# A change to a kernel

A Trainium2 kernel in raw Bass. Each change is traced through the code before it is run; then its result is given, and at the end why.

## The inputs

From the reference program:

~~~python
D_MODEL = 1024
BATCH = 1
SEQ = 128
DEPTH = 2
DEC_BATCH = 1
DEC_SEQ = 512
PAST_LEN = 128
GRID_W = 64
HEAD_DIM = 64
MLA_HEADS = 6
MLA_Q_LORA = 256
MLA_KV_LORA = 128
MLA_NOPE = 64
MLA_ROPE = 32
MLA_V = 64
NA_HEADS = 4
NA_WIN_ROWS = 8
NA_WIN_COLS = 16
GQA_HEADS = 6
GQA_KV_HEADS = 2
MIX_W = MLA_HEADS * MLA_V + NA_HEADS * HEAD_DIM + GQA_HEADS * HEAD_DIM
D_FF = -(-8 * D_MODEL // (3 * 256)) * 256
ROPE_THETA = 10000.0
Q_BLOCK = 128
EPS = 1e-6
NEG_INF = -1e30
OFF_CKV = MLA_Q_LORA
OFF_KROPE = OFF_CKV + MLA_KV_LORA
OFF_NA = OFF_KROPE + MLA_ROPE
OFF_GQA = OFF_NA + 3 * NA_HEADS * HEAD_DIM
OFF_GK = OFF_GQA + GQA_HEADS * HEAD_DIM
OFF_GV = OFF_GK + GQA_KV_HEADS * HEAD_DIM
IN_COLS = OFF_GV + GQA_KV_HEADS * HEAD_DIM
kernel_name = 'hybrid_mla_natten_gqa_diffusion_step'
~~~

The reference program's inputs, by name, type and shape:

~~~text
x_prompt: float32 [1, 128, 1024]
x_sample: float32 [1, 512, 1024]
cache_mla_ckv: float32 [1, 2, 128, 128]
cache_mla_krope: float32 [1, 2, 128, 32]
cache_na_k: float32 [1, 2, 128, 4, 64]
cache_na_v: float32 [1, 2, 128, 4, 64]
cache_gqa_k: float32 [1, 2, 128, 2, 64]
cache_gqa_v: float32 [1, 2, 128, 2, 64]
c: float32 [1, 1024]
c_ctx: float32 [1024]
w_ada: float32 [2, 1024, 6144]
b_ada: float32 [2, 6144]
norm_mix_g: float32 [2, 1024]
norm_ffn_g: float32 [2, 1024]
w_in: float32 [2, 1024, 1824]
mla_q_norm_g: float32 [2, 256]
mla_kv_norm_g: float32 [2, 128]
w_q_up: float32 [2, 256, 576]
w_kv_up: float32 [2, 128, 768]
na_rpb: float32 [2, 4, 15, 31]
gqa_q_norm_g: float32 [2, 64]
gqa_k_norm_g: float32 [2, 64]
w_out: float32 [2, 1024, 1024]
w_gate: float32 [2, 1024, 2816]
w_up: float32 [2, 1024, 2816]
w_down: float32 [2, 2816, 1024]
final_norm_g: float32 [1024]
~~~

## The kernel

This version passes the check below. Parts that the changes do not touch are left out, as marked.

~~~python
from contextlib import ExitStack
import concourse.bass as bass
from concourse import mybir
F32 = mybir.dt.float32
F32R = mybir.dt.float32r
ALU = mybir.AluOpType
ACT = mybir.ActivationFunctionType
AX = mybir.AxisListType
P = 128
DM = 1024
KD = DM // P
LAT, CTX, T = 512, 128, 640
HALF = T // 2
NT = T // P
DEPTH = 2
# ... lines 16 to 18 left out
G_K = OFF_G + 384
G_V = OFF_G + 512
OFF_NA = G_V + 128
NA_Q, NA_K, NA_V = OFF_NA, OFF_NA + 256, OFF_NA + 512
IN_COLS = OFF_NA + 768
G_CHUNKS = 4
IC = 6
ICW = IN_COLS // IC
QW = 576
FB = 2816 // 256
NADA = 48
ADA1 = 16
# ... lines 31 to 38 stand in the diff
KEYS = 768
WIN = 713
MLA_SCALE = 96.0 ** -0.5
HD_SCALE = 0.125
HEADS = [("na", h) for h in range(4)] + [("mla", h) for h in range(6)] + [("gqa", h) for h in range(6)]
PAIR_TILE = [3, 4, 0, 1, 2, 5, 6, 7]
NH = len(HEADS)
NP = NH // 2
UNITS = 5 * NH
TS = 5 * NH + NP
NA_M = [(0, 1), (0, 2), (1, 3), (2, 3)]
NA_OFF = [0, 256, 640, 1024]
# ... lines 51 to 57 left out
    kind, h = HEADS[g]
    return (h // 3, h % 3 == 0) if kind == "gqa" else (g % 2, True)
def prep_steps(g):
    kind, h = HEADS[g]
# ... lines 62 to 67 left out
def schedule():
    def before_bank7(g):
        steps = [("BM", g)] if HEADS[g][0] == "na" else []
        return steps + [("C", g)]
    slots = 5 * NH + 7
    extra = [[] for _ in range(2 * slots)]
    def spread(steps, first, count):
        for n, st in enumerate(steps):
            extra[2 * first + n * 2 * count // len(steps)].append(st)
# ... lines 77 to 123 left out
    return HEADS[2 * pair][0]
def v_at(pair):
    return pair if pair < 2 else pair - 3
def last_t_of(g):
    return T_AT[("T", g, 4)]
def build(nc, a, out):
    ctx = ExitStack()
    with ctx:
        def sem(name):
            return ctx.enter_context(nc.semaphore(name))
        def sb(name, shape, dt=F32, scope=ctx):
            return scope.enter_context(nc.sbuf_tensor(name, shape, dt))
# ... lines 136 to 141 stand in the diff
        coef = sb("coef", [P, 2, KD, 2])
        rstd = sb("rstd", [P, T])
        rms5 = sb("rms5", [P, NT])
        rstd5 = sb("rstd5", [P, NT])
        eps = sb("eps", [P, 1])
        warm = sb("warm", [P, 1])
        b_ada = sb("b_ada", [P, DEPTH, NADA])
        norm_g = sb("norm_g", [P, DEPTH, 2, KD])
        fin_g = sb("fin_g", [P, KD])
        qn_g = sb("qn_g", [P, DEPTH, 2])
        kv_g = sb("kv_g", [P, P])
        g8 = sb("g8", [P, 512])
# ... lines 154 to 185 left out
        silu_c = sb("silu_c", [P, 2, DM], F32, s2)
# ... lines 187 to 218 left out
        silu_f = sb("silu_f", [P, 2, DM], F32, s5)
# ... lines 220 to 228 left out
        ps = ctx.enter_context(nc.psum_tensor("ps", [P, 8, 512], F32))
# ... lines 230 to 233 left out
        cond_in = sem("cond_in")
# ... lines 235 to 238 left out
        silu_done = sem("silu_done")
# ... lines 240 to 267 left out
        cstat_rms = sem("cstat_rms")
        c_norm = sem("c_norm")
        cT_ps = sem("cT_ps")
        cT_hi = sem("cT_hi")
        cT_ready = sem("cT_ready")
        gsq = sem("gsq")
        gstat = sem("gstat")
        qm_ps = sem("qm_ps")
        qm_done = sem("qm_done")
        q_roped = sem("q_roped")
        g_norm = sem("g_norm")
        g_roped = sem("g_roped")
# ... lines 280 to 285 stand in the diff
        misc_hi = sem("misc_hi")
        misc_done = sem("misc_done")
        kc_hi = sem("kc_hi")
        v_hi = sem("v_hi")
        v_ready = sem("v_ready")
        s_ready = sem("s_ready")
        biased = sem("biased")
        max_ready = sem("max_ready")
        exp_done = sem("exp_done")
        rinv_ready = sem("rinv_ready")
        p_ready = sem("p_ready")
        pT_ps = sem("pT_ps")
# ... lines 298 to 320 left out
        dots = sem("dots")
# ... lines 322 to 332 left out
        def v_slots(pair, q, t0, n):
            v = V[:, pair % 2, q, t0:t0 + n, :]
            return bass.AP(tensor=v.tensor, offset=v.offset, ap=[list(v.ap[0]), [192, n], [128, 2], [1, 64]])
        def v_sources(g, q):
            kind, h = HEADS[g]
            pair = g // 2
            res = []
            for slot in range(2):
                c0 = NA_V + 64 * (h + slot) if kind == "na" else G_V + 64 * ((h + slot) // 3)
                cc = 64 * (h + slot) if kind == "na" else 64 * ((h + slot) // 3)
                cache = vc_na if kind == "na" else vc_g
                d0 = 128 * slot
                res.append((V[:, pair % 2, q, 0:NT, d0:d0 + 64], z[:, 0:NT, c0:c0 + 64], V[:, pair % 2, 0, 0:NT, d0:d0 + 64]))
                res.append((V[:, pair % 2, q, 5, d0:d0 + 64], cache[:, cc:cc + 64], V[:, pair % 2, 0, 5, d0:d0 + 64]))
            return res
# ... lines 348 to 353 stand in the diff
            slot = n % ring
            if slot < 2:
                where = ada_w[:, slot]
            elif l:
                where = ada_wf[:, slot - 2]
            elif slot < RING2:
                where = ada_wq[:, slot - 2]
            else:
                where = ada_w1[:, slot - RING2]
            return where, ada_in[slot], 16 * (len(slot_users(l, t)) + 1), dot_at(l, t)
        def dot_at(l, t):
            return l * NADA + t - BY_PE
        def slot_users(l, t):
            slot = ring_of(l, t)[1] % ring_of(l, t)[0]
            tiles = [(m, u) for m in range(l + 1) for u in range(0 if m else BY_PE, t if m == l else NADA)]
# ... lines 369 to 371 left out
        def in_flight(u, lag):
            return ([u - lag] if u >= lag else []) + (list(range(UNITS - lag, UNITS)) if u == UNITS - 1 else [])
# ... lines 374 to 377 left out
        def norm_unit(po, l, u):
# ... lines 379 to 382 left out
            elif kind == "na":
# ... lines 384 to 386 left out
            po.wait_ge(rinv_ready, l * UNITS + u + 1)
            po.tensor_scalar(t, t, rinv[:, u:u + 1], 1.0, ALU.mult, ALU.mult).then_inc(p_ready, 1)
        @block.sync
        def _(sp):
            def ada_load(l, t):
                dst, arrived, _, _ = ada_slot(l, t)
                before = slot_users(l, t)
                if before:
                    m, u = before[-1]
                    sp.wait_ge(dots, 2 * dot_at(m, u) + 2)
                sp.dma_start(dst, a["w_adaT"][l, t * P:(t + 1) * P, :]).then_inc(arrived, 16)
# ... lines 398 to 402 left out
            for l in range(DEPTH):
                if l == 0:
                    sp.dma_start(silu_c[:], a["cond"].unsqueeze(0).broadcast_to([P, 2, DM])).then_inc(cond_in, 16)
                    sp.dma_start(silu_k[:], a["condT"]).then_inc(cond_k_in, 16)
                    for t in FIRST:
                        ada_load(l, t)
# ... lines 409 to 423 left out
                    sp.dma_start(kc_na[64 * r:64 * r + 64], a["na_kT"][l]).then_inc(small_in, 16)
                    sp.dma_start(kc_g[64 * r:64 * r + 64], a["g_kT"][l]).then_inc(small_in, 16)
                sp.dma_start(kc_mla[:], a["ckvT"][l]).then_inc(small_in, 16)
                sp.dma_start(kc_pe[64:96, :], a["krT"][l]).then_inc(small_in, 16)
                sp.dma_start(vc_na[:], a["na_v"][l]).then_inc(small_in, 16)
                sp.dma_start(vc_g[:], a["g_v"][l]).then_inc(small_in, 16)
                for c in range(1, IC):
                    if c + 1 < IC:
                        wi_load(l, c + 1)
                    if c == 1:
                        sp.dma_start(wq_raw[:], a["w_q_up"][l].rearrange("(k p) n -> p k n", p=P)).then_inc(wq_in, 16)
                    if l == 0:
# ... lines 436 to 442 stand in the diff
                for name, c0, w in (("o_kr", OFF_KR, 32), ("o_nak", NA_K, 256), ("o_nav", NA_V, 256), ("o_gv", G_V, P)):
                    sp.dma_start(out[name][l], z[:, tile, c0:c0 + w]).then_inc(kv_out, 16)
                sp.wait_ge(c_norm, l * NT + NT)
                sp.dma_start(out["o_ckv"][l], z[:, tile, OFF_CKV:OFF_KR]).then_inc(norm_out, 16)
                for s in SCHED:
                    if s[0] == "GZ" and s[1] == NT - 1:
                        sp.wait_ge(g_norm, l * NT + NT)
                        sp.dma_start(out["o_gk"][l], z[:, tile, G_K:G_V]).then_inc(norm_out, 16)
                sp.wait_ge(misc_done, l * NM + NM)
                sp.wait_ge(v_ready, l * NV + NV)
                sp.wait_ge(kv_out, l * 64 + 64)
                sp.wait_ge(norm_out, l * 32 + 32)
                for o in range(KD):
                    if o >= 2:
                        sp.wait_ge(wo_ready, l * KD + o - 1)
                    sp.dma_start(wo_raw[:, o % 2], a["w_out"][l, :, o * P:(o + 1) * P]
                                 .rearrange("(k p) n -> p k n", p=P)).then_inc(wo_in[o % 2], 16)
                    if o == 1:
                        sp.wait_ge(o_ready, l * 2 * NP + 2 * NP)
                        sp.dma_start(gw_raw[:, 0], a["w_gate"][l, :, 0:256].rearrange("(k p) n -> p k n", p=P)).then_inc(gw_in, 16)
                        sp.dma_start(gw_raw[:, 1], a["w_up"][l, :, 0:256].rearrange("(k p) n -> p k n", p=P)).then_inc(gw_in, 16)
# ... lines 464 to 469 stand in the diff
                        ada_load(l + 1, t)
                for b in range(1, FB):
                    sp.wait_ge(gate_ready, 2 * (l * FB + b))
                    sp.wait_ge(up_ready, 2 * (l * FB + b))
                    sp.dma_start(gw_raw[:, 0], a["w_gate"][l, :, b * 256:(b + 1) * 256].rearrange("(k p) n -> p k n", p=P)).then_inc(gw_in, 16)
                    sp.dma_start(gw_raw[:, 1], a["w_up"][l, :, b * 256:(b + 1) * 256].rearrange("(k p) n -> p k n", p=P)).then_inc(gw_in, 16)
                    sp.wait_ge(dw_ready, l * FB + b)
                    sp.dma_start(dw_raw[:], a["w_down"][l, b * 256:(b + 1) * 256, :].rearrange("(j p) n -> p j n", p=P)).then_inc(dw_in, 16)
                    if l + 1 < DEPTH:
                        for t in AHEAD[b]:
                            ada_load(l + 1, t)
            for k in range(KD):
# ... lines 482 to 484 left out
            sp.wait_ge(kv_out, DEPTH * 64)
            sp.wait_ge(norm_out, DEPTH * 32)
        @block.tensor
        def _(pe):
            def split_mm(dst, lh, ll, rh, rl, start, stop):
                pe.matmul(dst, lh, rh, start=start, stop=False, skip_group_check=True)
                pe.matmul(dst, lh, rl, start=False, stop=False, skip_group_check=True)
                return pe.matmul(dst, ll, rh, start=False, stop=stop, skip_group_check=True)
            def token_sums(n, tile, first, last):
                bank = NORM_BANK[n]
                for t in range(NT):
                    m = pe.matmul(ps[:, bank, 2 * t:2 * t + 2], tile[:, t * P:(t + 1) * P], ones[:, 0:2],
                                  start=first and t == 0, stop=last, skip_group_check=True)
                return m
            def spread_rstd(n):
                pe.wait_ge(rstd5_ready, n + 1)
                for t in range(NT):
                    m = pe.matmul(ps[:, 6 + t // 4, (t % 4) * P:(t % 4 + 1) * P], rstd5[:, t:t + 1].broadcast_to([P, P]), ident[:],
                                  start=True, stop=True, skip_group_check=True)
                m.then_inc(rstd_ready, 1)
            def end_norm(n):
                pe.wait_ge(acc_pool, n // 2 * (KD - 3))
                pe.wait_ge(x_done, n // 2 * XD)
                token_sums(n, rstd, True, False)
                for k in (KD - 2, KD - 1):
                    pe.wait_ge(sq_ready, n * KD + k + 1)
# ... lines 511 to 516 stand in the diff
                pe.wait_ge(done, l * per_layer + n)
            def misc_step(l, what, g):
                kind, h = HEADS[g]
                take7(l)
                settled(pe, passed_pe)
                if what in ("Qa", "Qb"):
                    if kind == "mla" and g == 4:
                        pe.wait_ge(q_roped, 8 * l + 8)
                    if kind == "gqa" and what == "Qa" and h == 0:
                        pe.wait_ge(g_roped, l * 4 + 4)
                        settled(pe, passed_pe)
                if what == "Qa" or (what == "Ka" and kind != "mla") or what in ("Qb", "QKb"):
                    ts_ = range(4) if what in ("Qa", "Ka") else [4]
                    for t in ts_:
# ... lines 531 to 535 left out
                        else:
                            qc = (NA_Q if kind == "na" else OFF_G) + 64 * h
                            kc = NA_K + 64 * h if kind == "na" else G_K + 64 * (h // 3)
# ... lines 539 to 566 left out
            def ada_natural(pair):
                pe.wait_ge(ada_n_in[pair], 16)
                for t in range(2 * pair, 2 * pair + 2):
                    for k in range(KD):
                        m = pe.matmul(ps[:, 3, 2 * t:2 * t + 2], ada_n[:, pair, k, (t % 2) * P:(t % 2 + 1) * P], silu_k[:, k],
                                      start=t == 0 and k == 0, stop=k == KD - 1, skip_group_check=True)
                m.then_inc(ada_n_ps, 1)
            pe.wait_ge(ones_set, 1)
            for l in range(DEPTH):
# ... lines 576 to 604 left out
                            pe.wait_ge(z_done, l * IC * NT + n - 5)
                        for k in range(KD):
                            m = split_mm(ps[:, n % 6, 0:ICW], hT[:, k, 0, t * P:(t + 1) * P], hT[:, k, 1, t * P:(t + 1) * P],
                                         wi[:, c % 2, 0, k, :], wi[:, c % 2, 1, k, :], k == 0, k == KD - 1)
                        m.then_inc(z_ps, 1)
                pe.wait_ge(z_done, l * IC * NT + IC * NT)
                pe.wait_ge(const_in, 16 * 7)
                prev7[0] = (ada_done, 2, 2)
                misc_step(l, "Ka", 0)
                pe.wait_ge(c_norm, l * NT + NT)
                for e in range(3):
                    for t in range(4):
# ... lines 617 to 627 stand in the diff
                    t, j = n // 2, n % 2
                    if n >= 3:
                        pe.wait_ge(qm_done, l * 2 * NT + n - 2)
                    for e in range(2):
                        m = split_mm(ps[:, 4 + n % 3, 0:288], cqT[:, e, 0, t * P:(t + 1) * P], cqT[:, e, 1, t * P:(t + 1) * P],
                                     wq[:, e, 0, j * 288:(j + 1) * 288], wq[:, e, 1, j * 288:(j + 1) * 288], e == 0, e == 1)
                    m.then_inc(qm_ps, 1)
                pe.wait_ge(qm_done, l * 2 * NT + 2 * NT)
                pending = []
                def flush(keep):
                    while len(pending) > keep:
                        pending.pop(0)()
                for s in SCHED:
                    if s[0] == "S":
                        _, g, i = s
# ... lines 643 to 652 left out
                        elif kind == "na":
                            m0, m1 = NA_M[i]
                            w = (m1 - m0 + 1) * P
                            parts = [(bk, 0, w, m0 * P), (bk, w, P, LAT)]
                        else:
                            parts = [(bk, 0, HALF, 0), (bk + 1, 0, HALF, HALF)]
                        for n, (bank, c0, w, k0) in enumerate(parts):
                            dst = ps[:, bank, c0:c0 + w]
                            first = c0 == 0
                            if kind == "mla":
                                m = split_mm(dst, Q[0:96, gb, 0, qs], Q[0:96, gb, 1, qs], K[0:96, kb, 0, k0:k0 + w],
                                             K[0:96, kb, 1, k0:k0 + w], first, True)
                            else:
                                pe.matmul(dst, Q[:, gb, 0, qs], K[:, kb, 0, k0:k0 + w], start=first, stop=False,
                                          skip_group_check=True)
# ... lines 668 to 673 stand in the diff
                        n = T_AT[s]
                        if mt == 0:
                            pe.wait_ge(p_ready, l * UNITS + 5 * g + 4)
                        if n >= 2:
                            pe.wait_ge(pT_ready, l * TS + n - 1)
                        a0, a1 = na_range(mt) if kind == "na" else (0, 3)
                        for i in range(a0, a1 + 1):
                            if kind == "na":
                                m0, m1 = NA_M[i]
                                pos = (m1 - m0 + 1 if mt == 4 else mt - m0) * P
                            else:
                                pos = mt * P
# ... lines 686 to 809 left out
        def _(sc):
# ... lines 811 to 818 left out
            def rms(n):
                sc.wait_ge(ss_done, n + 1)
                sums = ps[:, NORM_BANK[n], 0:2 * NT].rearrange("p (t a) -> p t a", a=2)[:, :, 0]
                sc.activation(rms5[:], sums, ACT.Sqrt, scale=1.0 / DM, bias=eps[:]).then_inc(rms_ready, 1)
            def modulated(l, nrm):
                base = l * 2 * KD + nrm * KD
                own = (2 * l + nrm) * (KD - len(HF_DVE))
                sc.wait_ge(coef_done, l * 2 + nrm + 1)
                for k in range(KD):
# ... lines 828 to 831 left out
                    for q, (c0, c1) in enumerate(((0, LAT), (LAT, T))):
                        i = sc.activation(out[:, c0:c1], tn[:, k % 2, c0:c1], ACT.Identity,
                                          bias=mod[:, l, 24 * nrm + k, q:q + 1], scale=coef[:, nrm, k, q:q + 1])
                    if k in HF_DVE:
                        i.then_inc(h_hi, 1)
                    else:
                        own += 1
                        i.then_inc(hf_act, 1)
                        sc.wait_ge(hf_act, own)
                        sc.activation(hT[:, k, 0], hf[:, k % 2], ACT.Copy).then_inc(h_hi, 1)
            def cached_keys(l, g):
# ... lines 843 to 846 left out
                if kind == "na":
# ... lines 848 to 883 left out
            def exponentials(l, u):
# ... lines 885 to 894 left out
                elif kind == "na":
# ... lines 896 to 903 left out
            for l in range(DEPTH):
                if l == 0:
                    sc.wait_ge(cond_in, 16)
                    sc.activation(silu_c[:], silu_c[:], ACT.Silu).then_inc(silu_done, 1)
                    sc.wait_ge(cond_k_in, 16)
                    sc.activation(silu_k[:], silu_k[:], ACT.Silu).then_inc(silu_k_done, 1)
                    for dst, src in ((b_ada, a["b_ada"]), (norm_g, a["norm_g"]), (ident, a["ident"]), (fin_g, a["fin_g"]),
# ... lines 911 to 924 left out
                def g_rms():
                    sc.wait_ge(cstat_ms, 2 * l + 2)
                    sc.activation(stat[:, :, 2:10], stat[:, :, 2:10], ACT.Sqrt).then_inc(cstat_rms, 1)
# ... lines 928 to 935 left out
                for c in range(IC):
                    for t in range(NT):
# ... lines 938 to 940 left out
                        if c == 4 and t == (NT - 1 if (l == 0) else 1):
                            sc.wait_ge(cstat_ms, 2 * l + 1)
                            sc.activation(stat[:, :, 0:2], stat[:, :, 0:2], ACT.Sqrt).then_inc(cstat_rms, 1)
# ... lines 944 to 987 left out
                for s in SCHED:
# ... lines 989 to 991 left out
                    elif s[0] in ("T", "TP"):
# ... lines 993 to 995 left out
                        else:
                            a0, a1 = na_range(s[2]) if HEADS[s[1]][0] == "na" else (0, 3)
# ... lines 998 to 1021 left out
                    elif s[0] == "V":
                        g = s[1]
                        pair = g // 2
                        if pair >= 2:
                            sc.wait_ge(pv_done, l * TS + T_AT[("TP", pair - 2)] + 1)
                        for dst, src, _ in v_sources(g, 0):
                            i = sc.activation(dst, src, ACT.Copy)
                        i.then_inc(v_hi, 1)
                sc.activation(warm[:], eps[:], ACT.Sqrt)
                for o in range(KD):
                    sc.wait_ge(wo_in[o % 2], 16 * (l * (KD // 2) + o // 2 + 1))
                    if o >= 2:
                        sc.wait_ge(y_ps, l * XD + o - 1)
# ... lines 1035 to 1040 stand in the diff
                        sc.activation(gw[:, w, 0, :, cols], gw_raw[:, w, :, cols], ACT.Copy).then_inc(gw_hi, 1)
                sc.wait_ge(gw_in, 32 * l * FB + 32)
                gw_split(0, 0)
                gw_split(0, 1)
                for k in range(5, KD):
                    square(2 * l + 1, l * XD + 2, k)
# ... lines 1047 to 1055 stand in the diff
                        for hf_ in range(2):
                            sc.wait_ge(gu_ps, base * 2 + 4 * j + hf_ + 1)
                            sc.activation(sl[:, hf_], ps[:, 4 * j + hf_, 0:HALF], ACT.Silu).then_inc(sl_ready, 1)
                        if j == 0:
                            sc.wait_ge(dw_in, 16 * (l * FB + b) + 16)
                            sc.wait_ge(y_ps, l * XD + KD + b * KD)
                            sc.activation(dw[:, 0], dw_raw[:], ACT.Copy).then_inc(dw_hi, 1)
                        for hf_ in range(2):
                            sc.wait_ge(mm_ready, base + 2 * j + hf_ + 1)
                            sc.activation(act[:, j, 0, hf_ * HALF:(hf_ + 1) * HALF], mm[:, hf_], ACT.Copy).then_inc(act_hi, 1)
                        if not last:
                            if j == 0:
# ... lines 1068 to 1073 left out
                sc.activation(warm[:], eps[:], ACT.Sqrt)
                sc.wait_ge(act_ready, (l + 1) * FB * 4 + 1)
                for k in range(KD):
                    square(2 * l + 2, (l + 1) * XD + 1 - KD + 1, k)
                rms(2 * l + 2)
        @block.vector
        def _(ve):
            def f(t):
                return t.bitcast(F32)
            def lo(dst, src, hi):
                return ve.tensor_tensor(dst, src, f(hi), ALU.subtract)
            def ada(l, t):
                w, arrived, count, n = ada_slot(l, t)
                ve.wait_ge(arrived, count)
# ... lines 1088 to 1095 stand in the diff
                        ve.wait_ge(dots, after)
                    i = ve.scalar_tensor_tensor(out=junk, in0=w, scalar=1.0, in1=c[:, q], op0=ALU.mult,
                                                op1=ALU.mult, accum_out=mod[:, l, t, q:q + 1])
                    i.then_inc(dots, 1)
            def ada_bias(l, t0, t1):
                ve.wait_ge(dots, 2 * dot_at(l, t1))
                ve.tensor_tensor(mod[:, l, t0:t1, :], mod[:, l, t0:t1, :],
                                 b_ada[:, l, t0:t1].unsqueeze(2).broadcast_to([P, t1 - t0, 2]), ALU.add).then_inc(ada_done, 1)
            def coefs(l, nrm):
                t0 = 24 * nrm + 8
                ve.wait_ge(ada_done, 2 * l + nrm + 1)
                ve.scalar_tensor_tensor(out=coef[:, nrm], in0=mod[:, l, t0:t0 + KD, :], scalar=1.0,
                                        in1=norm_g[:, l, nrm, :].unsqueeze(2).broadcast_to([P, KD, 2]),
                                        op0=ALU.add, op1=ALU.mult).then_inc(coef_done, 1)
            def add_square(l, k):
                ve.wait_ge(sq_ready, (2 * l + 1) * KD + k + 1)
                if k == 1:
                    ve.tensor_tensor(rstd[:], sq[:, 0], sq[:, 1], ALU.add).then_inc(acc_dve, 1)
                elif k >= 2:
                    ve.wait_ge(acc_dve, l * (KD - 2) + k - 1)
                    ve.tensor_tensor(rstd[:], rstd[:], sq[:, k % 2], ALU.add).then_inc(acc_dve, 1)
# ... lines 1117 to 1121 left out
            def modulated(l, nrm):
                base = l * 2 * KD + nrm * KD
                own = (2 * l + nrm) * len(HF_DVE)
                ve.wait_ge(coef_done, 2 * l + nrm + 1)
                ve.wait_ge(rstd_ready, 2 * l + nrm + 1)
                for k in range(KD + 1):
                    if k < KD:
# ... lines 1129 to 1131 left out
                        if k in HF_DVE:
# ... lines 1133 to 1135 left out
                            own += 1
                            for q, (c0, c1) in enumerate(((0, LAT), (LAT, T))):
                                i = ve.tensor_scalar(hf[:, k % 2, c0:c1], tn[:, k % 2, c0:c1], coef[:, nrm, k, q:q + 1],
                                                     mod[:, l, 24 * nrm + k, q:q + 1], ALU.mult, ALU.add)
                            i.then_inc(hf_dve, 1)
                    if k >= 1:
                        if k - 1 in HF_DVE:
                            ve.wait_ge(hf_dve, own - (1 if k in HF_DVE else 0))
                        ve.wait_ge(h_hi, base + k)
                        lo(hT[:, k - 1, 1], hf[:, (k - 1) % 2], hT[:, k - 1, 0]).then_inc(h_ready, 1)
            def residual(l, y, o, banks, part):
                ve.wait_ge(y_ps, y)
                for hf_, c0, c1, q in ((0, 0, HALF, 0), (1, HALF, LAT, 0), (1, LAT, T, 1)):
                    s0 = c0 - hf_ * HALF
                    i = ve.scalar_tensor_tensor(out=x[:, o, c0:c1], in0=ps[:, banks + hf_, s0:s0 + c1 - c0],
                                                scalar=mod[:, l, part * KD + o, q:q + 1], in1=x[:, o, c0:c1],
                                                op0=ALU.mult, op1=ALU.add)
                i.then_inc(x_done, 1)
            def cached_keys(l, g):
                kind, h = HEADS[g]
                gb, (kb, new_keys) = g % 2, key_slot(g)
                if kind == "na":
# ... lines 1158 to 1165 left out
                if kind == "gqa" or kind == "na" and h < 2:
# ... lines 1167 to 1199 left out
            for l in range(DEPTH):
                if l == 0:
                    ve.wait_ge(silu_done, 1)
                    for t in FIRST[:9]:
                        ada(l, t)
                inverse(2 * l)
                if l == 0:
                    for t in FIRST[9:]:
                        ada(l, t)
                def g_sum(t, squares):
                    ve.wait_ge(gsq, l * NT + t + 1)
                    ve.tensor_reduce(stat[:, t, 2:10], squares.rearrange("p (h d) -> p h d", h=8), AX.X, ALU.add).then_inc(gstat, 1)
                def g_mean():
                    ve.wait_ge(gstat, l * NT + NT)
                    ve.tensor_scalar(stat[:, :, 2:10], stat[:, :, 2:10], 1.0 / 64, EPS, ALU.mult, ALU.add).then_inc(cstat_ms, 1)
                def g_scale(t):
# ... lines 1216 to 1220 left out
                    ve.tensor_tensor(zg, zg, stat[:, t, 2:10].unsqueeze(2).broadcast_to([P, 8, 64]), ALU.mult).then_inc(dve_own, 1)
# ... lines 1222 to 1227 left out
                if l == 0:
                    ve.wait_ge(const_in, 16 * 7)
                    ve.wait_ge(ada_n_ps, BY_PE // 2)
                    ve.tensor_tensor(mod[:, 0, 0:BY_PE, :], ps[:, 3, 0:2 * BY_PE].rearrange("p (t q) -> p t q", q=2),
                                     b_ada[:, 0, 0:BY_PE].unsqueeze(2).broadcast_to([P, BY_PE, 2]), ALU.add)
                    ada_bias(l, BY_PE, ADA1)
                    coefs(l, 0)
                modulated(l, 0)
                for c in range(1, IC):
                    wi_split(c)
                    if c == IC - 1:
                        ve.wait_ge(act_own, (l + 1) * 2 * NT)
                        ve.tensor_scalar(stat[:, :, 0:1], stat[:, :, 0:1], 1.0 / 256, EPS, ALU.mult, ALU.add)
                        ve.tensor_scalar(stat[:, :, 1:2], stat[:, :, 1:2], 1.0 / P, EPS, ALU.mult, ALU.add).then_inc(cstat_ms, 1)
# ... lines 1242 to 1245 left out
                    if l == 0:
                        for t in REST[REST_AT[c]:REST_AT[c + 1]]:
                            ada(l, t)
                    if c == 4:
                        ve.wait_ge(wqk_hi, 3 * l + 1)
                        lo(wq[:, :, 1, :], wq_raw[:], wq[:, :, 0, :]).then_inc(wq_ready, 1)
                ve.wait_ge(cstat_rms, 2 * l + 1)
                ve.reciprocal(stat[:, :, 0:2], stat[:, :, 0:2]).then_inc(cstat, 1)
                ve.wait_ge(cstat, 2 * l + 1)
                ve.wait_ge(small_in, (l + 1) * 160)
                for t in range(NT):
                    ve.tensor_scalar(z[:, t, 0:256], z[:, t, 0:256], stat[:, t, 0:1], None, ALU.mult)
                    ve.scalar_tensor_tensor(out=z[:, t, OFF_CKV:OFF_KR], in0=z[:, t, OFF_CKV:OFF_KR],
                                            scalar=stat[:, t, 1:2], in1=kv_g[:], op0=ALU.mult, op1=ALU.mult).then_inc(c_norm, 1)
                if l:
# ... lines 1261 to 1267 stand in the diff
                for e in range(4):
                    if e == 2:
                        misc_lo_part(l, "Qa", 0)
                    ve.wait_ge(cT_hi, l * 4 + e + 1)
                    if e < 2:
                        ve.scalar_tensor_tensor(out=cqT[:, e, 1, 0:LAT], in0=ps[:, e, :], scalar=qn_g[:, l, e:e + 1],
                                                in1=f(cqT[:, e, 0, 0:LAT]), op0=ALU.mult, op1=ALU.subtract).then_inc(cT_ready, 1)
                    elif e == 2:
                        lo(ckvT[:, 1, 0:LAT], ps[:, e, :], ckvT[:, 0, 0:LAT]).then_inc(cT_ready, 1)
                    else:
                        for q in range(2):
                            ve.scalar_tensor_tensor(out=cqT[:, q, 1, LAT:T], in0=ps[:, 3, q * P:(q + 1) * P],
# ... lines 1280 to 1285 left out
                for s in SCHED:
                    if s[0] == "S":
                        _, g, i = s
# ... lines 1289 to 1294 left out
                        elif kind == "na":
# ... lines 1296 to 1298 left out
                            ve.tensor_tensor(ps[:, bk, 0:w], ps[:, bk, 0:w], bias_h[:, g % 2, NA_OFF[i]:NA_OFF[i] + w],
                                             ALU.add).then_inc(biased, 1)
# ... lines 1301 to 1307 left out
                    elif s[0] in ("T", "TP"):
# ... lines 1309 to 1311 left out
                        else:
                            a0, a1 = na_range(s[2]) if HEADS[s[1]][0] == "na" else (0, 3)
# ... lines 1314 to 1316 left out
                    elif s[0] in ("OL", "OP"):
                        o = PAIR_TILE[s[1]]
                        part, bank, c0, c1 = (0, 6, 0, LAT) if s[0] == "OL" else (1, 7, LAT, T)
                        ve.wait_ge(o_hi, l * 2 * NP + 2 * s[1] + part + 1)
                        lo(hT[:, o, 1, c0:c1], ps[:, bank, 0:c1 - c0], hT[:, o, 0, c0:c1]).then_inc(o_ready, 1)
# ... lines 1322 to 1333 left out
                    elif s[0] == "V":
                        g = s[1]
                        ve.wait_ge(v_hi, l * NV + v_at(g // 2) + 1)
                        for dst, src, hi in v_sources(g, 1):
                            i = lo(dst, src, hi)
                        i.then_inc(v_ready, 1)
                    elif s[0] == "GZ" and l == 0:
                        g_scale(s[1])
                for o in range(KD):
                    ve.wait_ge(wo_hi, l * KD + o + 1)
                    lo(wo[:, o % 2, 1], wo_raw[:, o % 2], wo[:, o % 2, 0]).then_inc(wo_ready, 1)
                    if o >= 1:
# ... lines 1346 to 1351 stand in the diff
                    lo(gw[:, 0, 1, :, cols], gw_raw[:, 0, :, cols], gw[:, 0, 0, :, cols]).then_inc(gate_ready, 1)
                def up_lo(b, j):
                    cols = slice(j * P, (j + 1) * P)
                    ve.wait_ge(gw_hi, 4 * (l * FB + b) + 2 * j + 2)
                    lo(gw[:, 1, 1, :, cols], gw_raw[:, 1, :, cols], gw[:, 1, 0, :, cols]).then_inc(up_ready, 1)
                def down_lo(b):
                    ve.wait_ge(dw_hi, l * FB + b + 1)
# ... lines 1359 to 1364 stand in the diff
                up_lo(0, 0)
# ... lines 1366 to 1373 stand in the diff
                        ve.wait_ge(sl_ready, base + 2 * j + hf_ + 1)
                        ve.wait_ge(gu_ps, base * 2 + 4 * j + 2 + hf_ + 1)
                        ve.wait_ge(act_ready, base + (hf_ + 1 if j else 0) + 1)
                        ve.tensor_tensor(mm[:, hf_], sl[:, hf_], ps[:, 4 * j + 2 + hf_, 0:HALF], ALU.mult).then_inc(mm_ready, 1)
                    def act_lo(j, hf_):
                        ve.wait_ge(act_hi, base + 2 * j + hf_ + 1)
                        cols = slice(hf_ * HALF, (hf_ + 1) * HALF)
                        lo(act[:, j, 1, cols], mm[:, hf_], act[:, j, 0, cols]).then_inc(act_ready, 1)
                    ahead = AHEAD[b] if l + 1 < DEPTH else []
                    for j in range(2):
                        for t in ahead[2 * j:2 * j + 2]:
                            ada(l + 1, t)
# ... lines 1386 to 1396 left out
                    for t in ahead[4:]:
                        ada(l + 1, t)
                for b in range(FB):
                    ffn_block(b, b == FB - 1)
                if l + 1 < DEPTH:
                    ada_bias(l + 1, 0, ADA1)
                    coefs(l + 1, 0)
                    ada_bias(l + 1, ADA1, NADA)
                    coefs(l + 1, 1)
            inverse(2 * DEPTH)
            ve.wait_ge(rstd_ready, 2 * DEPTH + 1)
# ... lines 1408 to 1411 left out
        def _(po):
            def rotate(own, n, d, view, cos, sin, tmp):
# ... lines 1414 to 1417 left out
                for b in range(2):
                    po.tensor_tensor(t4[:, :, :, b, :], halves[:, :, :, 1 - b, :],
                                     s4[:, :, b, :].unsqueeze(1).broadcast_to([P, n, 2, w]), ALU.mult).then_inc(pool_own, 1)
                po.wait_ge(pool_own, own + 2)
                po.tensor_tensor(view, view, cos.unsqueeze(1).broadcast_to([P, n, d]), ALU.mult).then_inc(pool_own, 1)
                po.wait_ge(pool_own, own + 3)
                return po.tensor_tensor(view, view, tmp, ALU.add)
            OWN = 3 * 12
            po.memset(ones[:], 1.0).then_inc(ones_set, 1)
            po.memset(eps[:], EPS).then_inc(ones_set, 1)
            def add_squares(l):
                for k in range(1, KD - 2):
                    po.wait_ge(sq_ready, (2 * l + 2) * KD + k + 1)
                    if k == 1:
                        po.tensor_tensor(rstd[:], sq[:, 0], sq[:, 1], ALU.add).then_inc(acc_pool, 1)
                    else:
                        po.wait_ge(acc_pool, l * (KD - 3) + k - 1)
                        po.tensor_tensor(rstd[:], rstd[:], sq[:, k % 2], ALU.add).then_inc(acc_pool, 1)
            def window(l, h):
                v = a["rpb"][l, h, :]
                src = bass.AP(tensor=v.tensor, offset=v.offset, ap=[[15, 16], [1, 8], [1, WIN]])
                po.dma_start(win[:, 0:WIN], src).then_inc(win_in, 16)
            for l in range(DEPTH):
                def g_rotate(t, turn):
                    po.wait_ge(g_norm, l * NT + t + 1)
                    view = z[:, t, OFF_G:G_V].rearrange("p (h d) -> p h d", h=8)
                    tmp = turn.rearrange("p (h d) -> p h d", h=8)
                    if t:
                        po.wait_ge(g_roped, l * 4 + t)
                    rotate(l * OWN + (0 if l else 24) + 3 * t, 8, 64, view, rope[:, t, 0, 0:64], rope[:, t, 1, 0:64], tmp).then_inc(g_roped, 1)
                    po.wait_ge(g_roped, l * 4 + t + 1)
# ... lines 1449 to 1454 stand in the diff
                settled(po, passed_po)
                zeros = V[:, 0, 0, 0, 64:P].bitcast(F32)
                po.memset(bass.AP(tensor=zeros.tensor, offset=zeros.offset, ap=[list(zeros.ap[0]), [192, 24], [1, 64]]),
                          0.0).then_inc(vz_done, 1)
                turned = 0
                for s in SCHED:
                    if s[0] == "BM":
                        h = s[1]
                        po.wait_ge(win_in, 16 * (4 * l + h + 1))
                        if h >= 2:
                            po.wait_ge(max_ready, l * UNITS + 5 * (h - 1))
                        for n in range(4):
# ... lines 1467 to 1470 left out
                            src = bass.AP(tensor=w.tensor, offset=w.offset + WIN - 1 - 15 * kc0,
                                          ap=[list(w.ap[0]), [-15, cols], [-1, ROWS]])
                            c0 = NA_OFF[n]
                            i = po.tensor_tensor(bias_h[:, h % 2, c0:c0 + cols * ROWS].rearrange("p (c r) -> p c r", r=ROWS), src,
                                                 mask[:, c0 // ROWS:c0 // ROWS + cols].unsqueeze(2).broadcast_to([P, cols, ROWS]),
                                                 ALU.add)
                        i.then_inc(bias_ready, 1)
                        if h + 1 < 4:
                            po.wait_ge(bias_ready, l * 4 + h + 1)
                            window(l, h + 1)
                    elif s[0] in ("KR", "QR"):
                        t = s[1]
                        if t == 0 and s[0] == "KR":
                            po.wait_ge(kv_out, l * 64 + 64)
                        if t == 0 and s[0] == "QR":
                            po.wait_ge(qm_done, l * 2 * NT + 2 * NT)
                        if turned:
                            po.wait_ge(q_roped, l * 8 + turned)
                        if s[0] == "KR":
                            n, view = 1, z[:, t, OFF_KR:OFF_G].unsqueeze(1)
# ... lines 1491 to 1496 left out
                    elif s[0] == "S":
                        for u in in_flight(S_AT[s], 2):
                            norm_unit(po, l, u)
# ... lines 1500 to 1524 left out
    return rope, mask, np.eye(P, dtype=np.float32)
def kernel(**inputs):
# ... lines 1527 to 1533 left out
    rpb = rpb.reshape(DEPTH, 4, 63 * 15)[:, :, ::-1]
    w_in = np.concatenate([g["w_in"][:, :, :416], g["w_in"][:, :, 1184:], g["w_in"][:, :, 416:1184]], 2)
    feat = lambda v: v.reshape(*v.shape[:-1], -1, P)
    arrays = {
# ... lines 1538 to 1541 left out
        "b_ada": feat(g["b_ada"]).transpose(2, 0, 1),
# ... lines 1543 to 1552 left out
        "na_v": g["cache_na_v"][0].reshape(DEPTH, P, 256),
        "g_v": g["cache_gqa_v"][0].reshape(DEPTH, P, P),
# ... lines 1555 to 1558 left out
    outs = {"o_y": (DM, T), "o_ckv": (DEPTH, P, P), "o_kr": (DEPTH, P, 32), "o_nak": (DEPTH, P, 256),
            "o_nav": (DEPTH, P, 256), "o_gk": (DEPTH, P, P), "o_gv": (DEPTH, P, P)}
# ... lines 1561 to 1568 left out
    return (np.ascontiguousarray(y[LAT:])[None], np.ascontiguousarray(ys),
            r["out_o_ckv"][None], r["out_o_kr"][None], r["out_o_nak"].reshape(1, DEPTH, P, 4, 64),
            r["out_o_nav"].reshape(1, DEPTH, P, 4, 64), r["out_o_gk"].reshape(1, DEPTH, P, 2, 64),
            r["out_o_gv"].reshape(1, DEPTH, P, 2, 64))
~~~

## The check

Each version is built for the chip and then run in the instruction-level simulator with its race detector on. The run must end, and the outputs must be finite and agree with the reference within bounds. A version can fail by a data race, a semaphore race, a deadlock, NaN or inf, wrong values, a read of memory that it has not written, or a refusal by the build. The simulator fills memory that was never written with NaN and refuses most reads of bytes that still belong to an earlier tile.

## Change 1, to the kernel above

~~~diff
--- before.py
+++ after.py
@@ -31,8 +31,10 @@
 RING1, RING2, RING3 = 8, 3, 7
 BY_PE = 4
 FIRST = list(range(BY_PE, ADA1))
-REST = list(range(ADA1, NADA))
-REST_AT = [0, 0, 7, 14, 20, 26, 32]
+GATE = list(range(40, NADA))
+GATE_AT = [0, 0, 0, 0, 2, 4, 6, 7, 8]
+REST = list(range(ADA1, GATE[0]))
+REST_AT = [0, 0, 5, 10, 15, 20, 24]
 AHEAD = [list(range(NADA * b // (FB - 1), NADA * (b + 1) // (FB - 1))) for b in range(FB - 1)] + [[]]
 HF_DVE = (0, 4, 7)
 NORM_BANK = [5, 3, 5, 3, 5]
@@ -136,6 +138,7 @@
         x = sb("x", [P, KD, T])
         s0 = ExitStack()
         pT3 = sb("pT3", [P, 2, 512], F32R, s0)
+        still = sb("still", [P, 512], F32R, s0)
         s0.close()
         ada_w = sb("ada_w", [P, 2, DM])
         mod = sb("mod", [P, DEPTH, NADA, 2])
@@ -280,6 +283,7 @@
         kv_out = sem("kv_out")
         norm_out = sem("norm_out")
         vz_done = sem("vz_done")
+        still_set = sem("still_set")
         win_in = sem("win_in")
         bias_ready = sem("bias_ready")
         misc_ps = sem("misc_ps")
@@ -348,6 +352,8 @@
         def ring_of(l, t):
             if l:
                 return RING3, t
+            if t >= GATE[0]:
+                return 2, t - GATE[0]
             return (RING1, t - BY_PE) if t < ADA1 else (RING2, t - ADA1)
         def ada_slot(l, t):
             ring, n = ring_of(l, t)
@@ -436,7 +442,7 @@
                         for t in REST[REST_AT[c]:REST_AT[c + 1]]:
                             ada_load(l, t)
                 if l == 0:
-                    sp.wait_ge(dots, 2 * dot_at(0, NADA - 1) + 2)
+                    sp.wait_ge(dots, 2 * dot_at(0, REST[-1]) + 2)
                 sp.dma_start(wkv_raw[:], a["w_kv_up"][l]).then_inc(wkv_in, 16)
                 tile = NT - 1
                 sp.wait_ge(z_done, l * IC * NT + IC * NT)
@@ -464,6 +470,11 @@
                         sp.dma_start(dw_raw[:], a["w_down"][l, 0:256, :].rearrange("(j p) n -> p j n", p=P)).then_inc(dw_in, 16)
                         if l + 1 < DEPTH:
                             sp.dma_start(silu_f[:], a["cond"].unsqueeze(0).broadcast_to([P, 2, DM])).then_inc(cond_in, 16)
+                            for t in GATE[:2]:
+                                ada_load(l, t)
+                    if l == 0 and o >= 2:
+                        for t in GATE[2:][GATE_AT[o - 1]:GATE_AT[o]]:
+                            ada_load(l, t)
                 if l + 1 < DEPTH:
                     sp.wait_ge(y_ps, l * XD + KD)
                     for t in AHEAD[0]:
@@ -511,6 +522,9 @@
                     m = token_sums(n, sq[:, k % 2], False, k == KD - 1)
                 m.then_inc(ss_done, 1)
                 spread_rstd(n)
+            def keep_busy(bank, count):
+                for _ in range(count):
+                    pe.matmul(ps[:, bank, :], still[:, 0:P], still[:], start=True, stop=True, skip_group_check=True)
             prev7 = [None]
             def take7(l):
                 done, per_layer, n = prev7[0]
@@ -617,11 +631,15 @@
                         m = pe.transpose(ps[:, e, t * P:(t + 1) * P], z[:, t, e * P:(e + 1) * P], ident[:])
                     m.then_inc(cT_ps, 1)
                     if e == 1:
+                        pe.wait_ge(still_set, l + 1)
+                        keep_busy(4, 4)
                         misc_step(l, "Qa", 0)
                 for e in range(3):
                     m = pe.transpose(ps[:, 3, e * P:(e + 1) * P], z[:, 4, e * P:(e + 1) * P], ident[:])
                 m.then_inc(cT_ps, 1)
+                keep_busy(4, 4)
                 misc_step(l, "Qb", 0)
+                keep_busy(4, 3)
                 pe.wait_ge(cT_ready, l * 4 + 4)
                 pe.wait_ge(wq_ready, l + 1)
                 for n in range(2 * NT):
@@ -668,6 +686,8 @@
                                 m = pe.matmul(dst, Q[:, gb, 0, qs], K[:, kb, 1, k0:k0 + w], start=False, stop=True,
                                               skip_group_check=True)
                         m.then_inc(s_ready, 1)
+                        if kind == "na":
+                            keep_busy(1, 4 if u < 6 else 2)
                     elif s[0] == "T":
                         _, g, mt = s
                         kind = HEADS[g][0]
@@ -1035,6 +1055,10 @@
                     sc.activation(wo[:, o % 2, 0], wo_raw[:, o % 2], ACT.Copy).then_inc(wo_hi, 1)
                     if o >= 3:
                         square(2 * l + 1, l * XD + 2, o - 3)
+                    if o == 2 and l + 1 < DEPTH:
+                        sc.wait_ge(cond_in, 32)
+                        sc.activation(silu_f[:], silu_f[:], ACT.Silu).then_inc(silu_done, 1)
+                        sc.activation(warm[:], eps[:], ACT.Sqrt)
                 def gw_split(b, j):
                     cols = slice(j * P, (j + 1) * P)
                     for w in range(2):
@@ -1047,9 +1071,6 @@
                 rms(2 * l + 1)
                 modulated(l, 1)
                 sc.activation(warm[:], eps[:], ACT.Silu)
-                if l + 1 < DEPTH:
-                    sc.wait_ge(cond_in, 32)
-                    sc.activation(silu_f[:], silu_f[:], ACT.Silu).then_inc(silu_done, 1)
                 def ffn_block(b, last):
                     base = (l * FB + b) * 4
                     for j in range(2):
@@ -1088,8 +1109,8 @@
                 for q in range(2):
                     own = 2 * n + q
                     if l == 0:
-                        banks = ps[:, 0:2, :] if t < ADA1 else ps[:, 6:8, :]
-                        junk, after, c = banks.rearrange("p a b -> p (a b)"), own, silu_c
+                        banks = ps[:, 6:8, :] if t in REST else ps[:, 0:2, :]
+                        junk, after, c = banks.rearrange("p a b -> p (a b)"), own, silu_c if t < GATE[0] else silu_f
                     else:
                         junk, after, c = junk_f[:, q], own - 1, silu_f
                     if after:
@@ -1261,7 +1282,7 @@
                     for t in range(NT):
                         g_scale(t)
                 if l == 0:
-                    ada_bias(l, ADA1, NADA)
+                    ada_bias(l, ADA1, GATE[0])
                     coefs(l, 1)
                 cached_keys(l, 0)
                 misc_lo_part(l, "Ka", 0)
@@ -1346,6 +1367,11 @@
                         residual(l, l * XD + o, o - 1, 2 + 2 * ((o - 1) % 3), 2)
                     if o >= 4:
                         add_square(l, o - 3)
+                    if l == 0:
+                        if o == 3:
+                            ve.wait_ge(silu_done, 2)
+                        for t in GATE[GATE_AT[o]:GATE_AT[o + 1]]:
+                            ada(l, t)
                 def gate_lo(b, j):
                     cols = slice(j * P, (j + 1) * P)
                     ve.wait_ge(gw_hi, 4 * (l * FB + b) + 2 * j + 1)
@@ -1359,6 +1385,10 @@
                     lo(dw[:, 1], dw_raw[:], dw[:, 0]).then_inc(dw_ready, 1)
                 gate_lo(0, 0)
                 gate_lo(0, 1)
+                if l == 0:
+                    ve.wait_ge(dots, 2 * dot_at(0, NADA - 1) + 2)
+                    ve.tensor_tensor(mod[:, 0, GATE[0]:NADA, :], mod[:, 0, GATE[0]:NADA, :],
+                                     b_ada[:, 0, GATE[0]:NADA].unsqueeze(2).broadcast_to([P, KD, 2]), ALU.add)
                 add_square(l, 5)
                 residual(l, l * XD + KD, KD - 1, 2 + 2 * ((KD - 1) % 3), 2)
                 add_square(l, 6)
@@ -1366,8 +1396,6 @@
                 up_lo(0, 1)
                 inverse(2 * l + 1)
                 modulated(l, 1)
-                if l + 1 < DEPTH:
-                    ve.wait_ge(silu_done, 2)
                 def ffn_block(b, last):
                     base = (l * FB + b) * 4
                     def gated(j, hf_):
@@ -1449,6 +1477,8 @@
                 if l:
                     for t in range(4):
                         g_rotate(t, rstd[:, 0:512])
+                po.wait_ge(dots, 2 * dot_at(l, NADA - 1) + 2)
+                po.memset(still[:].bitcast(F32), 0.0).then_inc(still_set, 1)
                 po.wait_ge(z_done, l * IC * NT + IC * NT)
                 window(l, 0)
                 po.wait_ge(wi_ready, l * IC + IC)
~~~

### Trace

1. The diff, hunk by hunk.
- Constants: `GATE` = tiles 40..47, `GATE_AT`; `REST` = 16..39, with a new `REST_AT`.
- SBUF: `still`, [P, 512] F32R, in scope `s0`, which closes before `ada_w` is allocated.
- Semaphore `still_set`.
- `ring_of`: layer 0 tiles from 40 use ring 2 (the two `ada_w` slots).
- SP: the wait before `wkv_raw` now names `REST[-1]`; `GATE` loads move into the `w_out` loop.
- PE: `keep_busy` on bank 4 (near the `cT` transposes) and bank 1 (after "na" scores); a wait on `still_set`.
- ACT: the `silu_f` Silu moves to o == 2 of the `w_out` loop.
- DVE `ada`: `GATE` tiles use banks 0..1 and `silu_f`.
- DVE: the bias call ends at 40; `GATE` dots run in the `w_out` loop; a separate bias add follows `gate_lo(0, 1)`; the `silu_done` wait moves.
- Pool: a wait on `dots`, then the memset of `still`, placed before `window(l, 0)`.

2. Tables. `REST_AT = [0, 0, 5, 10, 15, 20, 24]` gives 5, 5, 5, 5 and 4 tiles for c = 1..5, in all 24 = 40 - 16. On DVE, `GATE_AT` gives o=3: 40, 41; o=4: 42, 43; o=5: 44, 45; o=6: 46; o=7: 47. On SP, 40 and 41 load at o == 1, and `GATE[2:][GATE_AT[o - 1]:GATE_AT[o]]` loads 42, 43 at o=4, 44, 45 at o=5 and 46, 47 at o=6. Every tile is loaded once and used once, and no use precedes its load in the loop.

3. Space and aliasing. Per partition `pT3` takes 2·512·4 = 4096 bytes and `still` 2048, so the pair takes 6144. `ada_w` takes 2·1024·4 = 8192. If the closed scope gives its range to `ada_w`, `still` lies over bytes 4096..6143, the first half of slot 1. That explains why Pool must wait for `ada` users before the memset. Space does not grow.

4. The counts of `dots`. `dot_at(0, t)` = t - 4, and `ada` increments `dots` twice per tile. `FIRST` holds 12 tiles, so 24. `REST` holds 24 tiles, so 48 more, total 72. `GATE` adds 16, total 88. SP's wait is 2·(39 - 4) + 2 = 72, reached in the input projection. `ada_bias(l, ADA1, GATE[0])` waits 2·36 = 72, also met. It covers tiles 16..39, and `coefs(l, 1)` reads 32..39, so the norm-2 coefficients are complete without `GATE`.

5. Does Pool's wait agree with these? The line is `po.wait_ge(dots, 2 * dot_at(l, NADA - 1) + 2)`. For l = 0: 2·(47 - 4) + 2 = 88. That is the total after all `GATE` tiles, not after `REST`. The memset with `.then_inc(still_set, 1)` stands right after it in the same Pool stream. So `still_set` stays 0 until the last `GATE` dot is done. For l = 1 the value is 2·(48 + 43) + 2 = 184; that is reached during layer 0's FFN, so only layer 0 is in question.

6. When can `dots` reach 88? Tile 47 is computed by DVE in `for o in range(KD)` at o = 7, and that loop follows the whole `for s in SCHED` loop in DVE's program. Its data is loaded by SP at o = 6, behind `sp.wait_ge(o_ready, l * 2 * NP + 2 * NP)` at o == 1, that is, 16 increments from the attention outputs. Even tile 40 needs that wait passed. No other printed line increments `dots`.

7. Can attention finish without `still_set`? PE, in the `cT` loop, at e == 1: `pe.wait_ge(still_set, l + 1)`, value 1 in layer 0, with no condition on l. After it in PE's order come `keep_busy(4, 4)`, `misc_step(l, "Qa", 0)`, the e = 2 transposes, `cT_ps`, the `wq` matmuls and all of `SCHED`. With PE held there, no scores, probabilities or outputs are made.

8. Might DVE still go on and reach the `GATE` tiles alone? DVE needs `ve.wait_ge(cT_hi, l * 4 + e + 1)` with e = 2, value 3. `cT_hi` is ACT's side of that stage; ACT's lines are left out, but the data are the e = 2 transposes in PSUM, which PE has not issued. Independently, the `SCHED` branch "OL" waits `o_hi` and then reads the output banks 6 and 7, and SP's load waits `o_ready`, which DVE raises there. So 40..47 can neither be loaded nor computed.

9. The cycle is then closed: Pool waits for `dots` 88 (value 72); PE waits for `still_set` 1 (value 0); DVE waits for PE's transposes; SP waits for `o_ready`. Pool also has not issued `window(0, 0)`, so the "na" bias would be missing too. It does not depend on timing: each engine's stream is in program order and these waits precede the work that would release them.

10. Is anything met earlier? Up to that wait, layer 0 runs its conditioning, norm and input projection as before, with a smaller `REST` spread over the same ring of 3 and banks 6..7: `banks = ps[:, 6:8, :] if t in REST else ps[:, 0:2, :]` keeps `FIRST` on 0..1. The first filler on bank 4 comes after the wait, so it never starts. The memset writes fp32 through a bitcast, and `still` feeds a 128-column stationary and a 512-column moving operand into one bank, both legal sizes. No refusal shows apart from a possible cycle search.

11. Remaining places, briefly. `silu_f` is loaded at o == 1, Silu at o == 2 behind `cond_in` 32, and DVE waits `silu_done` 2 at o == 3, before the first `GATE` dot; layer 1's dots follow, so the removed wait is covered. The gate bias add waits `dots` 88 before reading `mod` and precedes the `residual` of the FFN part in DVE order; whether its neighbours need a semaphore is moot here. Filler on bank 1 after "na" scores depends on left-out lines for its readers.

12. Weighing. The `GATE` split moved the last dots behind attention, while the `still` memset still waits for the last tile of the layer, and attention waits for the memset. Layer 0 stops with `dots` at 72 against 88, on every schedule. The forecast is a deadlock, ahead of any possible race on bank 1 or in `still`.

Verdict before the run: it deadlocks (chance of passing: 3 in 100).

### Result

The version deadlocked.

~~~text
DeadlockException: Deadlock detected!
simulate(): machine quiescent with 21 timeline(s) still parked — deadlock:
  core 0 I-10190: parked on SemWait { wait: SyncWait { sync_type: semaphore, id: 166, ant_name: Some("misc_hi"), wait_mode: sem_ge_imm, wait_value: Some(2), wait_reg: None }, receive_overhead_ns: 7 }
  core 0 I-1352: parked on SemWait { wait: SyncWait { sync_type: semaphore, id: 162, ant_name: Some("still_set"), wait_mode: sem_ge_imm, wait_value: Some(1), wait_reg: None }, receive_overhead_ns: 29 }
[cut]
~~~

## Trying a fix

Steps 5 to 9 found it: the message parks a `still_set` wait for 1, PE's; `misc_hi` for 2, likely DVE's, follows. The rest is cut. Pool needs layer 0's last dot before attention, 72 for `REST[-1]`; layer 1 keeps 184. Filler and its order against PE stay.

~~~diff
--- before.py
+++ after.py
@@ -1478,5 +1478,5 @@
                     for t in range(4):
                         g_rotate(t, rstd[:, 0:512])
-                po.wait_ge(dots, 2 * dot_at(l, NADA - 1) + 2)
+                po.wait_ge(dots, 2 * dot_at(l, NADA - 1 if l else REST[-1]) + 2)
                 po.memset(still[:].bitcast(F32), 0.0).then_inc(still_set, 1)
                 po.wait_ge(z_done, l * IC * NT + IC * NT)
~~~

At 72 every `FIRST` and `REST` read of `ada_w` is over, and no attention work is needed to get there, so the cycle opens. The `GATE` loads reuse the bytes of `still` only behind `o_ready` 16, after the filler's reads. Layer 1 still waits for 184. The risk left is a fault hidden so far: filler on bank 1 against left-out readers, or `GATE` junk in banks 0 and 1. Both look ordered, so a pass is likely. Chance of passing: 82 in 100.

The patched version passed the check.

The pass confirms that layer 0 now ends and that the check finds no race in `still` or in banks 0 and 1; the patched version was not run on a chip. The patch cures the fault and gives up neither filler nor the late `GATE` dots. Layer 1's value of 184 is unchanged. "Both look ordered" rested partly on left-out lines, and the pass now bears it out. The printed code shows no second place to mend.

## Why change 1 failed

The rule comes from the code: a wait must not need increments that lie behind the work it releases. Before the change every layer 0 dot ran ahead of attention, so the full count was safe to wait for there, and no memset of `still` hung on it. A chip would meet the same cycle: its engines also run their own streams and meet only through semaphores, so the kernel would hang (not run).

The trace in hindsight. Steps 5 to 7 decided it.

Steps 8 and 9 misplace two parked engines without changing the cycle. Its "DVE waits for PE's transposes" is false: at e == 2 `misc_lo_part(l, "Qa", 0)` precedes the `cT_hi` wait for 3, and the message shows a wait for `misc_hi` 2, likely there. Step 9's "SP waits for `o_ready`" is false: `sp.wait_ge(misc_done, l * NM + NM)` stands earlier in SP's stream and needs the held `misc_step` work.

Step 8 rested partly on ACT's left-out lines, and step 11 left bank 1's readers open. The patched version keeps those fillers unchanged, and its simulator pass shows no race there.

To carry over. When some producers of a counting semaphore are moved later in a kernel, recompute every wait on that count and check that none guards work which must finish before the moved producers can run.
